# A change to a kernel

A Trainium2 kernel in Tile. Each change is traced through the code before it is run; then its result is given, and at the end why.

## The inputs

From the reference program:

~~~python
D_MODEL = 2048
BATCH = 1
SEQ = 256
DEPTH = 2
N_A_LAYERS = DEPTH // 2
N_B_LAYERS = DEPTH - N_A_LAYERS
SSM_GROUP = 16
SSM_GROUPS = D_MODEL // SSM_GROUP
SSM_STATE = 64
SCAN_CHUNK = 128
HEAD_DIM = 128
N_HEADS = D_MODEL // HEAD_DIM
DILATION_CFG = ((128, 1), (512, 4), (2048, 16))
N_GROUPS = len(DILATION_CFG)
ATTN_BLOCK = 128
D_FF = -(-8 * D_MODEL // (3 * 256)) * 256
EPS = 1e-6
kernel_name = 'yoco_s5_dilated_window_hybrid'
_drawn_inputs = setup_inputs
def setup_inputs(seed: int = 0) -> dict:
    key = jax.random.key(seed)
    ks = jax.random.split(key, 24)
    f32 = jnp.float32
    d = D_MODEL
    qkv_w = N_HEADS * HEAD_DIM
    nrm = lambda k, shape, scale: jax.random.normal(k, shape, f32) * scale
    n_idx = jnp.arange(SSM_STATE, dtype=f32)
    x = jax.random.normal(ks[0], (BATCH, SEQ, d), f32)
    mix_norm = 1.0 + nrm(ks[1], (DEPTH, d), 0.02)
    ffn_norm = 1.0 + nrm(ks[2], (DEPTH, d), 0.02)
    ssm_a_re = -0.5 + nrm(ks[3], (N_A_LAYERS, SSM_GROUPS, SSM_STATE), 0.01)
    ssm_a_im = math.pi * n_idx + nrm(ks[4], (N_A_LAYERS, SSM_GROUPS, SSM_STATE), 0.01)
    ssm_log_dt = jax.random.uniform(ks[5], (N_A_LAYERS, SSM_GROUPS), f32, math.log(1e-3), math.log(1e-1))
    ssm_b_re = nrm(ks[6], (N_A_LAYERS, SSM_GROUPS, SSM_STATE, SSM_GROUP), SSM_GROUP ** -0.5)
    ssm_b_im = nrm(ks[7], (N_A_LAYERS, SSM_GROUPS, SSM_STATE, SSM_GROUP), SSM_GROUP ** -0.5)
    ssm_c_re = nrm(ks[8], (N_A_LAYERS, SSM_GROUPS, SSM_GROUP, SSM_STATE), SSM_STATE ** -0.5)
    ssm_c_im = nrm(ks[9], (N_A_LAYERS, SSM_GROUPS, SSM_GROUP, SSM_STATE), SSM_STATE ** -0.5)
    ssm_d = nrm(ks[10], (N_A_LAYERS, d), 1.0)
    w_glu = nrm(ks[11], (N_A_LAYERS, d, 2 * d), d ** -0.5)
    kv_norm = 1.0 + nrm(ks[12], (d,), 0.02)
    w_kv = nrm(ks[13], (d, 2 * qkv_w), d ** -0.5)
    k_norm = 1.0 + nrm(ks[14], (HEAD_DIM,), 0.02)
    w_q = nrm(ks[15], (N_B_LAYERS, d, N_GROUPS * qkv_w), d ** -0.5)
    q_norm = 1.0 + nrm(ks[16], (N_B_LAYERS, N_GROUPS, HEAD_DIM), 0.02)
    w_o = nrm(ks[17], (N_B_LAYERS, qkv_w, d), qkv_w ** -0.5)
    w_gate_up = nrm(ks[18], (DEPTH, d, 2 * D_FF), d ** -0.5)
    w_down = nrm(ks[19], (DEPTH, D_FF, d), D_FF ** -0.5)
    return {'x': x, 'mix_norm': mix_norm, 'ffn_norm': ffn_norm,
            'ssm_a_re': ssm_a_re, 'ssm_a_im': ssm_a_im, 'ssm_log_dt': ssm_log_dt,
            'ssm_b_re': ssm_b_re, 'ssm_b_im': ssm_b_im, 'ssm_c_re': ssm_c_re, 'ssm_c_im': ssm_c_im,
            'ssm_d': ssm_d, 'w_glu': w_glu, 'kv_norm': kv_norm, 'w_kv': w_kv, 'k_norm': k_norm,
            'w_q': w_q, 'q_norm': q_norm, 'w_o': w_o, 'w_gate_up': w_gate_up, 'w_down': w_down}
def setup_inputs(seed=0):
    import zlib
    import numpy as np
    out = dict(_drawn_inputs(seed))
    spreads = {}
    factors = {'mix_norm': 5.224,
     'ffn_norm': 2.847,
     'ssm_a_re': 8.0,
     'kv_norm': 6.842,
     'k_norm': 8.0,
     'q_norm': 8.0}
    for name, (base, spread) in spreads.items():
        noise = np.random.default_rng([zlib.crc32(name.encode()), seed]).standard_normal(out[name].shape)
        drawn = base * np.exp(spread * noise) if base else spread * noise
        out[name] = jnp.asarray(drawn.astype(out[name].dtype))
    for name, factor in factors.items():
        out[name] = (out[name] * factor).astype(out[name].dtype)
    return out
~~~

## The kernel

This version passes the check below.

~~~python
import math
from contextlib import ExitStack
import numpy as np
import concourse.bacc as bacc
import concourse.bass as bass
import concourse.tile as tile
from concourse import bass_utils, mybir
from concourse._compat import with_exitstack
FP32 = mybir.dt.float32
F32R = mybir.dt.float32r
I32 = mybir.dt.int32
AF = mybir.ActivationFunctionType
ALU = mybir.AluOpType
AX = mybir.AxisListType
PSUM = bass.MemoryType.PSUM
P = 128
D = 2048
SEQ = 256
KT = 16
DFF = 5632
NF = DFF // 512
NH = 16
HD = 128
NG = 3
GI = 16
NS = 64
EPS = 1e-6
SM_SCALE = float(HD) ** -0.5
BIG = 1e30
MAGIC = 12582912.0
LOG2E = 1.4426950408889634
LN2_HI = 0.693359375
LN2_LO = -2.12194440e-4
TWO_PI_1 = 6.28125
TWO_PI_2 = 0.0019350051879882812
TWO_PI_3 = 2.0 * math.pi - TWO_PI_1 - TWO_PI_2
SIN_C = [-1.66666666e-01, 8.33333133e-03, -1.98408945e-04, 2.75266386e-06, -2.39095852e-08]
COS_C = [-4.99999995e-01, 4.16666407e-02, -1.38884035e-03, 2.47618853e-05, -2.60770891e-07]
EXP_C = [1.0 / math.factorial(k) for k in range(8)]
NW = 17
NP = 20
NL = 10
NV = 10
NC = 0
NG_ = (11,)
NA = 60
NY = 6
NH_ = ((15, 17, 12, 18), (12, 12, 12, 12), (15, 15, 15, 15), (0, 0, 0, 0))
SPN = (6, 6, 4, 0)
class InOrder:
    def __init__(self, tc, engine):
        self.tc, self.engine = tc, engine
    def __getattr__(self, name):
        call = getattr(self.engine, name)
        return lambda *a, **k: self.tc.keep_in_program_order(call(*a, **k))
class Net:
    def __init__(self, ctx, tc, io):
        self.ctx, self.tc, self.nc, self.io = ctx, tc, tc.nc, io
        nc = self.nc
        self.const = ctx.enter_context(tc.tile_pool(name="const", bufs=1))
        self.xres = ctx.enter_context(tc.tile_pool(name="xres", bufs=2))
        self.act = ctx.enter_context(tc.tile_pool(name="act", bufs=6))
        self.ps_mm = ctx.enter_context(tc.tile_pool(name="ps_mm", bufs=4, space=PSUM))
        self.ps_tr = ctx.enter_context(tc.tile_pool(name="ps_tr", bufs=2, space=PSUM))
        self.ps_ms = ctx.enter_context(tc.tile_pool(name="ps_ms", bufs=2, space=PSUM))
        self.ident = self.const.tile([P, P], FP32, name="ident")
        self.mhalf = self.const.tile([P, 8], FP32, name="mhalf")
        nc.gpsimd.memset(self.mhalf, -0.5)
        self.now, self.todo = 0, {}
    def alloc_x(self):
        t = [self.xres.tile([P, 4, 512], FP32, name="xr", tag="xr") for _ in range(2)]
        self.x = [[t[th][:, nb] for nb in range(4)] for th in range(2)]
    def act_tile(self):
        return self.act.tile([P, 8, 2, SEQ], F32R, name="actt", tag="actt")
    def act_raw(self, shape):
        return self.act.tile(shape, FP32, name="actr", tag="actt")
    def open_weights(self):
        tc = self.tc
        self.wraw = self.ctx.enter_context(tc.tile_pool(name="wraw", bufs=3, side="right", reuse_waits="tile"))
        self.wsp = self.ctx.enter_context(tc.tile_pool(name="wsp", bufs=3, side="right", reuse_waits="tile"))
    def load_chunk(self, src):
        raw = self.wraw.tile([P, 4, 512], FP32, name="raw")
        self.nc.sync.dma_start(out=raw, in_=src)
        return raw
    def split(self, raw, half, scalar=None, vector=None):
        r = raw[:, 2 * half:2 * half + 2]
        hi = self.wsp.tile([P, 2, 512], F32R, name="whi")
        lo = self.wsp.tile([P, 2, 512], F32R, name="wlo")
        (scalar or self.nc.scalar).copy(out=hi, in_=r)
        (vector or self.nc.vector).tensor_tensor(out=lo, in0=r, in1=hi.bitcast(FP32), op=ALU.subtract)
        return [(hi[:, k], lo[:, k]) for k in range(2)]
    def warm(self, n, src, tensor):
        ps = self.ps_tr.tile([P, P], FP32, name="tr")
        for _ in range(n):
            tensor.matmul(ps, lhsT=src, rhs=src, start=True, stop=True)
    def open_block(self, n):
        return [[self.ps_mm.tile([P, 512], FP32, name="mm") for _ in range(2)], 0, n]
    def products(self, blk, ws, lhs, tensor=None):
        ps, k, n = blk
        matmul = (tensor or self.nc.tensor).matmul
        for hi, lo in ws:
            a = lhs[k]
            for th in range(2):
                ts = slice(th * P, (th + 1) * P)
                matmul(ps[th], lhsT=a[:, 0, ts], rhs=hi, start=(k == 0), stop=False)
                matmul(ps[th], lhsT=a[:, 0, ts], rhs=lo, start=False, stop=False)
                matmul(ps[th], lhsT=a[:, 1, ts], rhs=hi, start=False, stop=(k == n - 1))
            k += 1
        blk[1] = k
    def feed(self, blk, src, lhs):
        raw = self.load_chunk(src)
        for ws in [self.split(raw, half) for half in range(2)]:
            self.products(blk, ws, lhs)
            for f in self.todo.pop(self.now, ()):
                f()
            self.now += 1
    def defer(self, n, f):
        self.todo.setdefault(self.now + n, []).append(f)
    def flush(self):
        for t in sorted(self.todo):
            for f in self.todo.pop(t):
                f()
    def block(self, srcs, lhs):
        blk = self.open_block(4 * len(srcs))
        for src in srcs:
            self.feed(blk, src, lhs)
        return blk[0]
    def residual(self, nb, ps, dst=None):
        nc = self.nc
        for th in range(2):
            nc.vector.tensor_tensor(out=(self.x[th][nb] if dst is None else dst[th]),
                                    in0=self.x[th][nb], in1=ps[th], op=ALU.add)
    def stats_begin(self):
        self.ss = [self.const.tile([P, 4], FP32, name=f"ss{th}", tag=f"ss{th}", bufs=2) for th in range(2)]
    def stats(self, work, nb):
        nc = self.nc
        for th in range(2):
            junk = work.tile([P, 512], FP32, name="junk")
            nc.scalar.activation(out=junk, in_=self.x[th][nb], func=AF.Square,
                                 accum_out=self.ss[th][:, nb:nb + 1])
    def stats_end(self):
        nc = self.nc
        rs = []
        for th in range(2):
            m = self.const.tile([P, 1], FP32, name=f"m{th}", tag=f"m{th}", bufs=2)
            r = self.const.tile([P, 1], FP32, name=f"r{th}", tag=f"r{th}", bufs=2)
            nc.vector.tensor_reduce(out=m, in_=self.ss[th], axis=AX.X, op=ALU.add)
            nc.vector.tensor_scalar(out=m, in0=m, scalar1=1.0 / D, scalar2=EPS, op0=ALU.mult, op1=ALU.add)
            nc.gpsimd.tensor_tensor(out=r, in0=m, in1=self.mhalf[:, 0:1], op=ALU.pow)
            rs.append(r)
        return rs
    def xT_part(self, nb, sets):
        nc = self.nc
        for kp in range(2):
            ps = self.ps_tr.tile([P, 2, SEQ], FP32, name="tr")
            for k in range(2):
                for th in range(2):
                    c = (2 * kp + k) * P
                    nc.tensor.transpose(out=ps[:, k, th * P:(th + 1) * P], in_=self.x[th][nb][:, c:c + P],
                                        identity=self.ident)
            for k in range(2):
                kt = 4 * nb + 2 * kp + k
                for gains, lhs in sets:
                    a, g = lhs[kt], gains[:, kt:kt + 1]
                    nc.scalar.activation(out=a[:, 0], in_=ps[:, k], func=AF.Copy, scale=g)
                    nc.vector.scalar_tensor_tensor(out=a[:, 1], in0=ps[:, k], scalar=g,
                                                   in1=a[:, 0].bitcast(FP32), op0=ALU.mult, op1=ALU.subtract)
    def new_lhs(self):
        t = [self.act_tile() for _ in range(2)]
        return [t[k // 8][:, k % 8] for k in range(KT)]
    def gain_tile(self, name):
        t = self.const.tile([P, KT], FP32, name=name)
        self.nc.sync.dma_start(out=t, in_=self.io[name])
        return t
    def s5_glu(self):
        tc, nc, io = self.tc, self.nc, self.io
        late = tc.alloc_tile_pool(name="s5late", bufs=1)
        early = tc.alloc_tile_pool(name="s5early", bufs=1, side="right")
        V = nc.vector
        T, A, G, W = (InOrder(tc, e) for e in (nc.tensor, nc.scalar, nc.gpsimd, nc.vector))
        xc = self.act_raw([P, 32, 2, 4, GI])
        spp = early.tile([P, 3, 64], FP32, name="spp")
        nc.sync.dma_start(out=spp, in_=io["sp"])
        pairs = early.tile([P, P], FP32, name="pairs")
        nc.sync.dma_start(out=pairs, in_=io["pairs"])
        for q in range(2):
            nc.sync.dma_start(out=xc[:, 16 * q:16 * q + 16], in_=io["x_c"][:, 16 * q:16 * q + 16])
        masks = late.tile([P, 2], FP32, name="masks")
        nc.sync.dma_start(out=masks, in_=io["masks"])
        nc.sync.dma_start(out=self.ident, in_=io["ident"])
        def tl(nm, n=64, dt=FP32):
            return early.tile([P, n], dt, name=nm)
        def ts(out, i, s1, s2, o0, o1=None):
            if o1 is None:
                V.tensor_scalar(out=out, in0=i, scalar1=s1, scalar2=None, op0=o0)
            else:
                V.tensor_scalar(out=out, in0=i, scalar1=s1, scalar2=s2, op0=o0, op1=o1)
        def stt(out, i, s, j, o0, o1):
            V.scalar_tensor_tensor(out=out, in0=i, scalar=s, in1=j, op0=o0, op1=o1)
        def tt(out, i, j, o, eng=None):
            (eng or V).tensor_tensor(out=out, in0=i, in1=j, op=o)
        def exp(out, x, nm):
            t, n, e = tl(nm + "t"), tl(nm + "n"), tl(nm + "e", 64, I32)
            ts(x, x, -87.0, 88.0, ALU.max, ALU.min)
            ts(t, x, LOG2E, MAGIC, ALU.mult, ALU.add)
            ts(n, t, -MAGIC, None, ALU.add)
            stt(x, n, -LN2_HI, x, ALU.mult, ALU.add)
            stt(x, n, -LN2_LO, x, ALU.mult, ALU.add)
            ts(e, n, float(2 ** 23), float(127 * 2 ** 23), ALU.mult, ALU.add)
            ts(t, x, EXP_C[7], None, ALU.mult)
            for k in range(6, 0, -1):
                stt(t, t, EXP_C[k], x, ALU.add, ALU.mult)
            stt(out, t, 1.0, e.bitcast(FP32), ALU.add, ALU.mult)
        ub = [self.act_raw([P, 16, 2, 2, NS])]
        mt = self.act_raw([P, 4, 64, GI])
        sts = [self.act_raw([P, NS, 2, 32]) for _ in range(2)]
        ub.append(self.act_raw([P, 16, 2, 2, NS]))
        G.memset(mt[:, 0:3], 0.0)
        for st in sts:
            G.memset(st[:, 0], 0.0)
        state = {0: (sts[0], 0), 1: (sts[1], 0), 2: (sts[1], 16), 3: (sts[0], 16)}
        gps = {}
        def gain(qr):
            bt = early.tile([P, 2, 16, GI], FP32, name="bt", tag="bt", bufs=1)
            nc.sync.dma_start(out=bt, in_=io["b"][:, :, 16 * qr:16 * qr + 16])
            gb = early.tile([P, 16, GI], FP32, name="gb", bufs=2)
            nc.sync.dma_start(out=gb, in_=io["gain_b"][:, 16 * qr:16 * qr + 16])
            if qr < 2:
                g = early.tile([P, 2, 16, 4, GI], FP32, name="gp", tag="gp", bufs=2)
            else:
                g = self.xres.tile([P, 2, 16, 4, GI], FP32, name="gp", tag="xr")
            tt(g[:, :, :, 3], bt, gb.unsqueeze(1).broadcast_to([P, 2, 16, GI]), ALU.mult, G)
            gps[qr] = g
        def c_load(qr):
            ct = late.tile([P, 2, 16, GI], FP32, name="ct", tag="fd", bufs=4)
            nc.sync.dma_start(out=ct, in_=io["c"][:, :, 16 * qr:16 * qr + 16])
            return ct
        gain(0)
        cts = {qr: c_load(qr) for qr in range(4)}
        ds = late.tile([P, 2, 64], FP32, name="ds")
        dmask = late.tile([P, GI], FP32, name="dmask")
        nc.sync.dma_start(out=ds, in_=io["dsk"])
        nc.sync.dma_start(out=dmask, in_=io["dmask"])
        ssc = early.tile([P, 2, 4], FP32, name="ssc")
        for q in range(2):
            for s in range(4):
                junk = early.tile([P, 32, GI], FP32, name="xjunk", tag="gt", bufs=4)
                A.activation(out=junk, in_=xc[:, 16 * q:16 * q + 16, :, s].rearrange("p j x i -> p (j x) i"),
                             func=AF.Square, accum_out=ssc[:, q, s:s + 1])
        ps = self.ps_ms.tile([P, 4], FP32, name="ms")
        for q in range(2):
            T.matmul(ps, lhsT=pairs, rhs=ssc[:, q], start=(q == 0), stop=(q == 1))
        rc = early.tile([P, 4], FP32, name="rc")
        self.warm(NW, pairs, T)
        lr, dt, mag = tl("lr"), tl("dt"), tl("mag")
        li = spp[:, 1]
        ldt = tl("ldt")
        V.tensor_copy(out=ldt, in_=spp[:, 2])
        exp(dt, ldt, "e1")
        ang, q, sn, cs = tl("ang"), tl("q"), tl("sn"), tl("cs")
        tt(ang, li, dt, ALU.mult)
        ts(q, ang, 1.0 / (2.0 * math.pi), MAGIC, ALU.mult, ALU.add)
        ts(q, q, -MAGIC, None, ALU.add)
        stt(ang, q, -TWO_PI_1, ang, ALU.mult, ALU.add)
        stt(ang, q, -TWO_PI_2, ang, ALU.mult, ALU.add)
        stt(ang, q, -TWO_PI_3, ang, ALU.mult, ALU.add)
        ts(ang, ang, 0.5, None, ALU.mult)
        tt(q, ang, ang, ALU.mult)
        for dst, cc in ((sn, SIN_C), (cs, COS_C)):
            ts(dst, q, cc[4], None, ALU.mult)
            for k in range(3, -1, -1):
                stt(dst, dst, cc[k], q, ALU.add, ALU.mult)
        stt(sn, sn, 1.0, ang, ALU.add, ALU.mult)
        ts(cs, cs, 1.0, None, ALU.add)
        xr = tl("xr")
        ts(lr, spp[:, 0], -1e-4, None, ALU.min)
        tt(xr, lr, dt, ALU.mult)
        exp(mag, xr, "e2")
        lam = early.tile([P, 2, 64], FP32, name="lam")
        t1, t2 = tl("t1"), tl("t2")
        stt(t1, sn, 2.0, cs, ALU.mult, ALU.mult)
        tt(lam[:, 1], t1, mag, ALU.mult)
        stt(t2, sn, -2.0, sn, ALU.mult, ALU.mult)
        stt(lam[:, 0], t2, 1.0, mag, ALU.add, ALU.mult)
        def form(nm, z, eng=V):
            f = late.tile([P, 2, 2, 64], FP32, name=nm)
            eng.tensor_copy(out=f[:, 0, 0], in_=z[:, 0])
            eng.tensor_copy(out=f[:, 1, 1], in_=z[:, 0])
            eng.tensor_copy(out=f[:, 1, 0], in_=z[:, 1])
            eng.tensor_scalar(out=f[:, 0, 1], in0=z[:, 1], scalar1=-1.0, scalar2=None, op0=ALU.mult)
            return f
        def cmul(out, f, z, eng=V):
            pr = early.tile([P, 2, 2, 64], FP32, name="pr", tag="gprv", bufs=1)
            tt(pr, f, z.unsqueeze(1).broadcast_to([P, 2, 2, 64]), ALU.mult, eng)
            tt(out, pr[:, :, 0], pr[:, :, 1], ALU.add, eng)
        pf = [form("pf1", lam, W)]
        W.tensor_scalar(out=rc, in0=ps, scalar1=1.0 / D, scalar2=EPS, op0=ALU.mult, op1=ALU.add)
        G.tensor_tensor(out=rc, in0=rc, in1=self.mhalf[:, 0:4], op=ALU.pow)
        pw = [lam]
        def power(eng=V):
            k = len(pf) + 1
            z = early.tile([P, 2, 64], FP32, name=f"pw{k}")
            cmul(z, pf[0], pw[-1], eng)
            pw.append(z)
            pf.append(form(f"pf{k}", z, eng))
        power(W)
        power(W)
        def scale_x(h):
            for s in range(4):
                v = xc[:, 16 * h:16 * h + 16, :, s].rearrange("p j x i -> p (j x) i")
                A.activation(out=v, in_=v, func=AF.Copy, scale=rc[:, s:s + 1])
        def build_u(h):
            for q4 in range(4):
                ps = (self.ps_tr.tile([P, 4, 2, NS], FP32, name="tr") if q4 < 2 else
                      self.ps_ms.tile([P, 4, 2, NS], FP32, name="ms"))
                for j in range(4):
                    for y in range(2):
                        src = xc[64 * h:64 * h + 64, 2 * (4 * q4 + j) + y].rearrange("p x s i -> p (x s i)")
                        T.transpose(out=ps[:, j, y], in_=src,
                                    identity=self.ident[64 * h:64 * h + 64, 64 * h:64 * h + 64])
                for xx in range(2):
                    A.activation(out=ub[h][:, 4 * q4:4 * q4 + 4, :, xx], in_=ps, func=AF.Copy,
                                 scale=masks[:, xx:xx + 1])
        gts = {}
        def taps(qr, eng, nm):
            mo = 16 * qr
            g = gps[qr]
            b = g[:, :, :, 3]
            for s in range(2, -1, -1):
                f = pf[2 - s][:, :, :, mo:mo + 16]
                for k in range(2):
                    pr = early.tile([P, 2, 16, GI], FP32, name="gpr", tag="gpr" + nm, bufs=1)
                    tt(pr, f[:, k].unsqueeze(3).broadcast_to([P, 2, 16, GI]), b, ALU.mult, eng)
                    tt(g[:, k, :, s], pr[:, 0], pr[:, 1], ALU.add, eng)
        def taps_T(qr):
            g = gps[qr]
            gts[qr] = []
            for j2 in range(4):
                gtt = early.tile([P, 2, 2, P], FP32, name="gt", tag="gt", bufs=4)
                gts[qr].append(gtt)
                ps = self.ps_tr.tile([P, 2, 2, P], FP32, name="tr")
                for j in range(2):
                    for ri in range(2):
                        T.transpose(out=ps[:, j, ri],
                                    in_=g[:, ri, 4 * j2 + 2 * j:4 * j2 + 2 * j + 2].rearrange("p x s i -> p (x s i)"),
                                    identity=self.ident)
                A.copy(out=gtt, in_=ps)
        def inject(qr):
            st, mo = state[qr]
            for j2 in range(4):
                ps = self.ps_mm.tile([P, 2, 2, 2, NS], FP32, name="mm")
                for j in range(2):
                    ju = (qr % 2) * 8 + 2 * j2 + j
                    for ri in range(2):
                        for y in range(2):
                            T.matmul(ps[64 * y:64 * y + 64, j, ri],
                                     lhsT=gts[qr][j2][:, j, ri, 64 * y:64 * y + 64],
                                     rhs=ub[qr // 2][:, ju, y].rearrange("p x c -> p (x c)"),
                                     start=True, stop=True)
                for j in range(2):
                    m0 = mo + 4 * j2 + 2 * j
                    A.copy(out=st[:, 1:64, :, m0:m0 + 2].rearrange("p c r m -> p r m c"),
                           in_=ps[:, j, :, :, 0:63])
        cp = late.tile([P, 2, 64, GI], FP32, name="cp")
        cf = late.tile([P, 2, 2, 64], FP32, name="cform")
        def coefs():
            den, nr = tl("den"), tl("nr")
            ni = lam[:, 1]
            yield lambda: tt(t1, lr, lr, ALU.mult, W)
            yield lambda: tt(t2, li, li, ALU.mult, W)
            yield lambda: W.tensor_scalar(out=nr, in0=lam[:, 0], scalar1=-1.0, scalar2=None, op0=ALU.add)
            yield lambda: tt(den, t1, t2, ALU.add, W)
            yield lambda: tt(t1, nr, lr, ALU.mult, W)
            yield lambda: tt(t2, ni, li, ALU.mult, W)
            yield lambda: W.reciprocal(out=den, in_=den)
            yield lambda: tt(t1, t1, t2, ALU.add, W)
            yield lambda: tt(t2, nr, li, ALU.mult, W)
            yield lambda: tt(cf[:, 0, 0], t1, den, ALU.mult, W)
            yield lambda: tt(t1, ni, lr, ALU.mult, W)
            yield lambda: W.tensor_scalar(out=cf[:, 1, 1], in0=cf[:, 0, 0], scalar1=-1.0, scalar2=None,
                                          op0=ALU.mult)
            yield lambda: tt(t1, t2, t1, ALU.subtract, W)
            yield lambda: tt(cf[:, 0, 1], t1, den, ALU.mult, W)
            yield lambda: W.tensor_copy(out=cf[:, 1, 0], in_=cf[:, 0, 1])
        def cmulb(out, f, src, nm, eng):
            pr = (early.tile([P, 2, 16, GI], FP32, name="gpr", tag="gprv", bufs=1) if eng is W else
                  late.tile([P, 2, 16, GI], FP32, name="fpr", bufs=1))
            yield lambda: tt(pr, f.unsqueeze(3).broadcast_to([P, 2, 16, GI]), src, ALU.mult, eng)
            yield lambda: tt(out, pr[:, 0], pr[:, 1], ALU.add, eng)
        def build_c(qr, eng, nm):
            mo = 16 * qr
            for k in range(2):
                yield from cmulb(cp[:, k, mo:mo + 16], cf[:, k, :, mo:mo + 16], cts[qr], nm, eng)
        def m_operand(qr, j4):
            m0 = 16 * qr + 8 * j4
            cb = early.tile([P, 2, 4, 2, 32], FP32, name="cb", tag="cb", bufs=2)
            src = cp[:, :, m0:m0 + 8].rearrange("p r (j x) o -> p r j (x o)", x=2)
            for y in range(2):
                A.activation(out=cb[:, :, :, y], in_=src, func=AF.Copy, scale=masks[:, y:y + 1])
            return cb
        def build_m(qr, cbs):
            ps = self.ps_ms.tile([P, 8, 2, 2, GI], FP32, name="ms")
            for j in range(8):
                for ri in range(2):
                    T.matmul(ps[:, j], lhsT=gps[qr][:, ri, 2 * j:2 * j + 2].rearrange("p x s i -> p (x s i)"),
                             rhs=cbs[j // 4][:, ri, j % 4].rearrange("p y c -> p (y c)"),
                             start=(ri == 0), stop=(ri == 1))
            return ps
        def store_m(qr, ps):
            mo = 16 * qr
            for xx in range(2):
                r = slice(64 * xx, 64 * xx + 64)
                A.copy(out=mt[r, 3, mo:mo + 16].rearrange("p (j y) o -> p j y o", y=2), in_=ps[r, :, :, xx])
        def finish_m(qr):
            mo = 16 * qr
            dst = mt[:, 3, mo:mo + 16]
            dsm = late.tile([P, 16, GI], FP32, name="dsm")
            tt(dsm, ds[:, 0, mo:mo + 16].unsqueeze(2).broadcast_to([P, 16, GI]),
               dmask.unsqueeze(1).broadcast_to([P, 16, GI]), ALU.mult, G)
            tt(dst, dst, dsm, ALU.add, G)
            for t in range(3):
                n = 16 * (t + 1)
                for xx in range(2):
                    nc.sync.dma_start(out=mt[64 * xx:64 * xx + n, t, mo:mo + 16],
                                      in_=mt[64 * xx + 64 - n:64 * xx + 64, 3, mo:mo + 16])
        def scan(nm, st, c0, m0, w, eng):
            f = pf[3][:, :, :, m0:m0 + w]
            pr = late.tile([P, 2, 2, w], FP32, name="spr" + nm)
            sm = late.tile([P, 2, w], FP32, name="ssm" + nm)
            def step(c):
                h, v = st[:, c, :, c0:c0 + w], st[:, c + 1, :, c0:c0 + w]
                yield lambda: tt(pr, f, h.unsqueeze(1).broadcast_to([P, 2, 2, w]), ALU.mult, eng)
                yield lambda: tt(sm, pr[:, :, 0], pr[:, :, 1], ALU.add, eng)
                yield lambda: tt(v, v, sm, ALU.add, eng)
            for c in range(63):
                yield from step(c)
        def run(n, *its):
            for _ in range(n):
                for it in its:
                    op = next(it, None)
                    if op is not None:
                        op()
        fds = {}
        def powers(qr, eng, nm):
            mo = 16 * qr
            if qr < 2:
                fds[qr] = [late.tile([P, 2, 16, GI], FP32, name="fd", tag="fd", bufs=4) for _ in range(4)]
            else:
                buf = self.xres.tile([P, 4, 2, 16, GI], FP32, name="fdx", tag="xr")
                fds[qr] = [buf[:, t] for t in range(4)]
            for t in range(4):
                for k in range(2):
                    yield from cmulb(fds[qr][t][:, k], pf[t][:, :, k, mo:mo + 16], cp[:, :, mo:mo + 16], nm, eng)
        fb = {}
        def spread(qr):
            bd = [late.tile([P, 2, 2, 4, 8, GI], FP32, name="fbd", tag="fbd", bufs=2) for _ in range(2)]
            fb[qr] = bd
            for j4 in range(2):
                for t in range(4):
                    for y in range(2):
                        yield lambda j4=j4, t=t, y=y: A.activation(
                            out=bd[j4][:, y, :, t], in_=fds[qr][t][:, :, 8 * j4:8 * j4 + 8], func=AF.Copy,
                            scale=masks[:, y:y + 1])
        def y_local(qr, j4, pool, nm):
            ps = pool.tile([P, 4, 4, 2, GI], FP32, name=nm)
            for j in range(4):
                jq = 4 * j4 + j
                for y in range(2):
                    for xx in range(2):
                        T.matmul(ps[64 * xx:64 * xx + 64, j, :, y],
                                 lhsT=ub[qr // 2][:, (qr % 2) * 8 + jq, y, xx],
                                 rhs=mt[:, :, 2 * (8 * qr + jq) + y],
                                 start=(j == 0 and y == 0), stop=False, skip_group_check=True)
            return ps
        def y_state(qr, j4, ps):
            st, mo = state[qr]
            for j in range(4):
                for ri in range(2):
                    for xx in range(2):
                        mq = 2 * (4 * j4 + j) + xx
                        T.matmul(ps[64 * xx:64 * xx + 64, j],
                                 lhsT=st[:, 0:64, ri, mo + mq],
                                 rhs=fb[qr][j4][:, :, ri, :, mq - 8 * j4].rearrange("p y t o -> p t y o"),
                                 start=False, stop=(ri == 1), skip_group_check=True)
            gm = late.tile([P, 4, 4, 2, GI], FP32, name="gm", tag="gm", bufs=2)
            A.activation(out=gm.rearrange("p t j y o -> p j t (y o)"),
                         in_=ps.rearrange("p j t y o -> p j t (y o)"), func=AF.Gelu_apprx_tanh)
            return gm
        def y_T(qr, j4, gm, gtile):
            pt = self.ps_tr.tile([P, 4, 2, NS], FP32, name="tr")
            for t in range(4):
                T.transpose(out=pt[:, t], in_=gm[:, t].rearrange("p j y o -> p (j y o)"), identity=self.ident)
            for xx in range(2):
                kt = 2 * (2 * (qr % 2) + j4) + xx
                hi = gtile[:, kt, 0].rearrange("p (c t) -> p t c", t=4)
                lo = gtile[:, kt, 1].rearrange("p (c t) -> p t c", t=4)
                A.copy(out=hi, in_=pt[:, :, xx])
                tt(lo, pt[:, :, xx], hi.bitcast(FP32), ALU.subtract, W)
        gain(1)
        for h in range(2):
            scale_x(h)
        taps(0, W, "v")
        power(W)
        build_u(0)
        taps_T(0)
        inject(0)
        taps(1, G, "g")
        gain(2)
        taps(2, G, "g")
        run(99, coefs())
        run(99, build_c(0, W, "v"))
        sa = scan("a", sts[0], 0, 0, 16, W)
        run(4, sa, build_c(1, W, "v"))
        gain(3)
        taps(3, G, "g")
        for qr in range(2, 4):
            run(99, build_c(qr, G, "g"))
        tt(ds[:, 0], ds[:, 0], ds[:, 1], ALU.mult, G)
        taps_T(1)
        build_u(1)
        inject(1)
        taps_T(2)
        inject(2)
        ms = {}
        for qr in range(4):
            ms[qr] = build_m(qr, [m_operand(qr, j4) for j4 in range(2)])
            if qr:
                store_m(qr - 1, ms[qr - 1])
            if qr == 0:
                taps_T(3)
                inject(3)
        store_m(3, ms[3])
        f0 = powers(0, G, "g")
        run(8, f0)
        finish_m(0)
        finish_m(1)
        run(8, f0)
        finish_m(2)
        finish_m(3)
        run(16, powers(1, G, "g"))
        run(16, spread(0))
        sb = scan("b", sts[1], 0, 16, 32, W)
        sc = scan("c", sts[0], 16, 48, 16, W)
        for qr in (2, 3):
            run(16, powers(qr, G, "g"))
        warm = late.tile([P, 1], FP32, name="warm")
        A.activation(out=warm, in_=masks[:, 0:1], func=AF.Gelu_apprx_tanh)
        run(NA - 4, sa)
        early.release()
        self.open_weights()
        yl = {0: [y_local(0, j4, self.ps_mm, "mm") for j4 in range(2)]}
        for i in range(3 * 63 - NA - NL):
            run(1, sa, sb)
            if i * NC // (3 * 63 - NA) != (i + 1) * NC // (3 * 63 - NA):
                run(1, sc)
        gtile = [self.act_tile() for _ in range(2)]
        lhs = [gtile[k // 8][:, k % 8] for k in range(KT)]
        order = [(blk, nb, c) for c in range(4) for blk, nb in ((0, 4), (1, 0))]
        blks, raws, ws = {}, {}, {}
        def prepare(i):
            if i < 16:
                blk, nb, c = order[i // 2]
                if i % 2 == 0:
                    raws[i // 2] = self.load_chunk(io["w_glu"][nb, c])
                ws[i] = self.split(raws[i // 2], i % 2, A, G if i in NG_ else W)
        for i in range(2):
            prepare(i)
        run(NL, sa, sb)
        self.warm(NV, self.ident, T)
        gms = [y_state(0, j4, yl[0][j4]) for j4 in range(2)]
        run(NP, sb, sc)
        for j4 in range(2):
            y_T(0, j4, gms[j4], gtile[0])
            run(NY, sb, sc)
        for qr in range(4):
            nxt = spread(qr + 1) if qr < 3 else iter(())
            for h in range(4):
                i = 4 * qr + h
                prepare(i + 2)
                b = order[i // 2][0]
                if b not in blks:
                    blks[b] = self.open_block(KT)
                if h == 3 and qr < 3:
                    run(999, sb if qr < 2 else sc)
                    gms = [y_state(qr + 1, j4, yl[qr + 1][j4]) for j4 in range(2)]
                for k, w in enumerate(ws.pop(i)):
                    self.products(blks[b], [w], lhs, T)
                    if h == 3 and qr < 3:
                        y_T(qr + 1, k, gms[k], gtile[(qr + 1) // 2])
                run(SPN[h], nxt)
                run(NH_[qr][h], sb, sc)
                if h == 1 and qr < 3:
                    yl[qr + 1] = [y_local(qr + 1, j4, self.ps_ms, "ms") for j4 in range(2)]
        gb0, vb0 = blks[0], blks[1]
        late.release()
        with tc.tile_pool(name="glu", bufs=2, reuse_waits="tile") as work:
            gains = {n: self.gain_tile(n) for n in ("g_ffn0", "g_mix1", "g_kv", "g_ffn1")}
            self.alloc_x()
            for th in range(2):
                for nb in range(4):
                    nc.sync.dma_start(out=self.x[th][nb], in_=io["x_t"][th][:, nb * 512:(nb + 1) * 512])
            self.stats_begin()
            for nb in range(4):
                ps = gb0[0] if nb == 0 else self.block([io["w_glu"][4 + nb, c] for c in range(4)], lhs)
                sg = []
                for th in range(2):
                    s = work.tile([P, 512], FP32, name="sg", bufs=4)
                    nc.scalar.activation(out=s, in_=ps[th], func=AF.Sigmoid)
                    sg.append(s)
                ps = vb0[0] if nb == 0 else self.block([io["w_glu"][nb, c] for c in range(4)], lhs)
                for th in range(2):
                    nc.vector.tensor_tensor(out=sg[th], in0=ps[th], in1=sg[th], op=ALU.mult)
                    nc.vector.tensor_tensor(out=self.x[th][nb], in0=self.x[th][nb], in1=sg[th], op=ALU.add)
                self.stats(work, nb)
                if nb == 0:
                    nxt = [(gains["g_ffn0"], self.new_lhs())]
                self.xT_part(nb, nxt)
            return [l for _, l in nxt], self.stats_end(), gains
    def ffn(self, layer, lhs, rs, nxt=None, out=None):
        nc, io = self.nc, self.io
        with self.tc.tile_pool(name=f"ffn{layer}", bufs=2, reuse_waits="tile") as work:
            rr = None
            for phase, fbs in enumerate((range(0, 6), range(6, NF))):
                hts = {}
                for f in fbs:
                    sg, hh = [], []
                    ps = self.block([io["w_gu"][layer, f, c] for c in range(4)], lhs)
                    for th in range(2):
                        s = work.tile([P, 512], FP32, name="sg", bufs=4)
                        nc.scalar.activation(out=s, in_=ps[th], func=AF.Silu, scale=rs[th])
                        sg.append(s)
                    ps = self.block([io["w_gu"][layer, NF + f, c] for c in range(4)], lhs)
                    for th in range(2):
                        nc.vector.scalar_tensor_tensor(out=sg[th], in0=ps[th], scalar=rs[th], in1=sg[th],
                                                       op0=ALU.mult, op1=ALU.mult)
                    i = f - fbs[0]
                    if i % 2 == 0:
                        ht = self.act_tile()
                    for kp in range(2):
                        pt = self.ps_tr.tile([P, 2, SEQ], FP32, name="tr")
                        for k in range(2):
                            for th in range(2):
                                c = (2 * kp + k) * P
                                nc.tensor.transpose(out=pt[:, k, th * P:(th + 1) * P], in_=sg[th][:, c:c + P],
                                                    identity=self.ident)
                        k0 = 4 * (i % 2) + 2 * kp
                        nc.scalar.copy(out=ht[:, k0:k0 + 2, 0], in_=pt)
                        nc.vector.tensor_tensor(out=ht[:, k0:k0 + 2, 1], in0=pt,
                                                in1=ht[:, k0:k0 + 2, 0].bitcast(FP32), op=ALU.subtract)
                    for k in range(4):
                        hts[4 * i + k] = ht[:, 4 * (i % 2) + k]
                last = phase == 1
                if last and out is None:
                    self.stats_begin()
                    nxt = [(g, self.new_lhs()) for g in nxt]
                for nb in range(4):
                    ps = self.block([io["w_down"][layer, nb, f] for f in fbs], hts)
                    if last and out is not None:
                        for th in range(2):
                            o = work.tile([P, 512], FP32, name="o")
                            nc.vector.tensor_tensor(out=o, in0=self.x[th][nb], in1=ps[th], op=ALU.add)
                            nc.scalar.dma_start(out=out[th][:, nb * 512:(nb + 1) * 512], in_=o)
                    else:
                        self.residual(nb, ps)
                    if last and out is None:
                        self.stats(work, nb)
                        self.xT_part(nb, nxt)
            if out is None:
                return [l for _, l in nxt], self.stats_end()
    def attention(self, kvl, ql, rs, gain):
        nc, io, tc = self.nc, self.io, self.tc
        work = tc.alloc_tile_pool(name="attn", bufs=2, reuse_waits="tile")
        dm0 = work.tile([P, NG, P], FP32, name="dm0", bufs=1)
        dm1 = work.tile([P, NG, SEQ], FP32, name="dm1", bufs=1)
        hg = work.tile([P, 4], FP32, name="hg", bufs=1)
        nc.sync.dma_start(out=dm0, in_=io["dist0"])
        nc.sync.dma_start(out=dm1, in_=io["dist1"])
        nc.sync.dma_start(out=hg, in_=io["headg"])
        r2 = []
        for th in range(2):
            t = work.tile([P, 1], FP32, name=f"r2{th}", bufs=1)
            nc.vector.tensor_scalar(out=t, in0=rs[th], scalar1=rs[th], scalar2=1.0 / HD, op0=ALU.mult, op1=ALU.mult)
            r2.append(t)
        def head_norm(ps):
            ssq = work.tile([P, 2, 4], FP32, name="ssq")
            sc = work.tile([P, 2, 4], FP32, name="sc")
            ns = []
            for th in range(2):
                sq = work.tile([P, 4, HD], FP32, name="sq", bufs=1)
                nc.scalar.activation(out=sq, in_=ps[th].rearrange("p (h e) -> p h e", h=4), func=AF.Square)
                nc.vector.tensor_reduce(out=ssq[:, th], in_=sq, axis=AX.X, op=ALU.add)
                nc.vector.tensor_scalar(out=ssq[:, th], in0=ssq[:, th], scalar1=r2[th], scalar2=EPS,
                                        op0=ALU.mult, op1=ALU.add)
            nc.gpsimd.tensor_tensor(out=sc, in0=ssq, in1=self.mhalf.rearrange("p (a b) -> p a b", a=2), op=ALU.pow)
            for th in range(2):
                nc.vector.tensor_scalar(out=sc[:, th], in0=sc[:, th], scalar1=rs[th], scalar2=None, op0=ALU.mult)
                qs = work.tile([P, 4, HD], FP32, name="qs", bufs=2)
                nc.vector.tensor_tensor(out=qs, in0=ps[th].rearrange("p (h e) -> p h e", h=4),
                                        in1=sc[:, th].unsqueeze(2).broadcast_to([P, 4, HD]), op=ALU.mult)
                ns.append(qs)
            return ns
        def heads_T(ns, hp):
            pt = self.ps_tr.tile([P, 2, SEQ], FP32, name="tr")
            for hh in range(2):
                for th in range(2):
                    nc.tensor.transpose(out=pt[:, hh, th * P:(th + 1) * P], in_=ns[th][:, 2 * hp + hh],
                                        identity=self.ident)
            return pt
        kT = self.act_raw([P, NH, SEQ])
        vv = self.act_raw([P, 2, D])
        def k_T(ns, nb, hp):
            pt = heads_T(ns, hp)
            h = 4 * nb + 2 * hp
            nc.scalar.activation(out=kT[:, h:h + 2], in_=pt, func=AF.Copy, scale=hg[:, 3:4])
        for nb in range(4):
            ps = self.block([io["w_kv"][nb, c] for c in range(4)], kvl)
            ns = head_norm(ps)
            for hp in range(2):
                self.defer(2 + hp, lambda ns=ns, nb=nb, hp=hp: k_T(ns, nb, hp))
        for nb in range(4):
            ps = self.block([io["w_kv"][4 + nb, c] for c in range(4)], kvl)
            for th in range(2):
                nc.scalar.activation(out=vv[:, th, nb * 512:(nb + 1) * 512], in_=ps[th], func=AF.Copy,
                                     scale=rs[th])
        oT = self.new_lhs()
        qT, pps, pTs = {}, {}, {}
        def q_T(ns, b, hp):
            pt = heads_T(ns, hp)
            if hp == 0:
                qT[b] = work.tile([P, 4, SEQ], FP32, name="qT", bufs=4)
            for k in range(2):
                u = 2 * hp + k
                g = (4 * b + u) % NG
                nc.scalar.activation(out=qT[b][:, u], in_=pt[:, k], func=AF.Copy, scale=hg[:, g:g + 1])
        def scores(h, th):
            us = [NG * h + g for g in range(NG)]
            q = [qT[u // 4][:, u % 4] for u in us]
            cs = [-(2.0 ** (-8.0 * (u + 1) / (NG * NH))) / SM_SCALE for u in us]
            n = P * (th + 1)
            sc = work.tile([P, NG, n], FP32, name=f"s{th}", bufs=1)
            dm = dm0 if th == 0 else dm1
            if th == 0:
                pa = self.ps_tr.tile([P, NG, P], FP32, name="tr")
                pss = [pa[:, g] for g in range(NG)]
            else:
                pa = self.ps_ms.tile([P, 2, SEQ], FP32, name="ms")
                pb = self.ps_ms.tile([P, SEQ], FP32, name="ms")
                pss = [pa[:, 0], pa[:, 1], pb]
            for g in range(NG):
                nc.tensor.matmul(pss[g], lhsT=q[g][:, th * P:(th + 1) * P], rhs=kT[:, h, 0:n],
                                 start=True, stop=True)
            for g in range(NG):
                nc.vector.scalar_tensor_tensor(out=sc[:, g], in0=dm[:, g], scalar=cs[g], in1=pss[g],
                                               op0=ALU.mult, op1=ALU.add)
            mx = work.tile([P, 1], FP32, name="mx")
            nc.vector.tensor_reduce(out=mx, in_=sc.rearrange("p g n -> p (g n)"), axis=AX.X, op=ALU.max)
            nc.vector.tensor_scalar(out=mx, in0=mx, scalar1=-SM_SCALE, scalar2=None, op0=ALU.mult)
            z = work.tile([P, 1], FP32, name="z")
            nc.scalar.activation(out=sc, in_=sc, func=AF.Exp, scale=SM_SCALE, bias=mx, accum_out=z)
            nc.vector.reciprocal(out=z, in_=z)
            pr = work.tile([P, n], FP32, name=f"p{th}", bufs=2)
            nc.scalar.activation(out=pr, in_=sc[:, 0], func=AF.Copy, scale=z)
            for g in range(1, NG):
                nc.vector.scalar_tensor_tensor(out=pr, in0=sc[:, g], scalar=z, in1=pr,
                                               op0=ALU.mult, op1=ALU.add)
            pps[h, th] = pr
        def p_T(h):
            pp = [pps.pop((h, th)) for th in range(2)]
            pt = self.ps_tr.tile([P, 3, P], FP32, name="tr")
            nc.tensor.transpose(out=pt[:, 0], in_=pp[0], identity=self.ident)
            nc.tensor.transpose(out=pt[:, 1], in_=pp[1][:, 0:P], identity=self.ident)
            nc.tensor.transpose(out=pt[:, 2], in_=pp[1][:, P:SEQ], identity=self.ident)
            pTs[h] = work.tile([P, 3, P], FP32, name="pT", bufs=1)
            nc.scalar.copy(out=pTs[h], in_=pt)
        def values(h):
            pT = pTs.pop(h)
            po = self.ps_ms.tile([P, SEQ], FP32, name="ms")
            nc.tensor.matmul(po, lhsT=vv[:, 0, h * HD:(h + 1) * HD], rhs=pT[:, 0:2].rearrange("p a b -> p (a b)"),
                             start=True, stop=False)
            nc.tensor.matmul(po[:, P:SEQ], lhsT=vv[:, 1, h * HD:(h + 1) * HD], rhs=pT[:, 2],
                             start=False, stop=True)
            a = oT[h]
            nc.scalar.copy(out=a[:, 0], in_=po)
            nc.vector.tensor_tensor(out=a[:, 1], in0=po, in1=a[:, 0].bitcast(FP32), op=ALU.subtract)
        NQ = NG * 4
        QD, HD0, SP, S1, PT, PV = (2, 1), (5, 3), (4, 3), 1, 5, 7
        free = self.now
        for b in range(NQ):
            ps = self.block([io["w_q"][b, c] for c in range(4)], ql)
            ns = head_norm(ps)
            end = b == NQ - 1
            for hp in range(2):
                self.defer(QD[end] + hp, lambda ns=ns, b=b, hp=hp: q_T(ns, b, hp))
            for h in range((4 * b) // NG, (4 * b + 4) // NG):
                at = max(free, self.now + HD0[end])
                free = at + (SP[1] if b >= NQ - 2 else SP[0])
                for d, f in ((0, lambda h: scores(h, 0)), (S1, lambda h: scores(h, 1)), (PT, p_T), (PV, values)):
                    self.defer(at + d - self.now, lambda f=f, h=h: f(h))
        blks = [self.open_block(NH) for _ in range(2)]
        for c in range(3):
            for nb in range(2):
                self.feed(blks[nb], io["w_o"][nb, c], oT)
        self.flush()
        self.stats_begin()
        nxt = (gain, self.new_lhs())
        for nb in range(4):
            if nb < 2:
                self.feed(blks[nb], io["w_o"][nb, 3], oT)
                ps = blks[nb][0]
            else:
                ps = self.block([io["w_o"][nb, c] for c in range(4)], oT)
            self.residual(nb, ps)
            for th in range(2):
                junk = work.tile([P, 512], FP32, name="sq", tag="sq", bufs=1)
                nc.scalar.activation(out=junk, in_=self.x[th][nb], func=AF.Square,
                                     accum_out=self.ss[th][:, nb:nb + 1])
            self.xT_part(nb, [nxt])
        rs = self.stats_end()
        work.release()
        return nxt[1], rs
@with_exitstack
def yoco_kernel(ctx: ExitStack, tc: tile.TileContext, io: dict):
    net = Net(ctx, tc, io)
    (l0,), rs, gains = net.s5_glu()
    (kvl, ql), rs = net.ffn(0, l0, rs, nxt=[gains["g_kv"], gains["g_mix1"]])
    l1, rs = net.attention(kvl, ql, rs, gains["g_ffn1"])
    net.ffn(1, l1, rs, out=io["out"])
def _chunks(w):
    k, n = w.shape
    return np.ascontiguousarray(w.reshape(k // 512, 4, P, n // 512, 512).transpose(3, 0, 2, 1, 4))
def _layouts(x, mix_norm, ffn_norm, ssm_a_re, ssm_a_im, ssm_log_dt, ssm_b_re, ssm_b_im, ssm_c_re, ssm_c_im,
             ssm_d, w_glu, kv_norm, w_kv, k_norm, w_q, q_norm, w_o, w_gate_up, w_down):
    f = np.float32
    ca = np.ascontiguousarray
    def gmaj(a):
        r = a.reshape((32, 2, 2) + a.shape[1:])
        return r
    def pstate(a):
        return gmaj(a).transpose(1, 3, 0, 2).reshape(P, 64)
    ldt = np.broadcast_to(ssm_log_dt[0][:, None], (128, NS))
    sp = np.stack([pstate(ssm_a_re[0]), pstate(ssm_a_im[0]), pstate(ldt)], axis=1)
    def pb(a):
        return gmaj(a).transpose(1, 3, 0, 2, 4).reshape(P, 64, GI)
    b = np.stack([pb(ssm_b_re[0]), pb(ssm_b_im[0])], axis=1)
    cT = [ssm_c_re[0].transpose(0, 2, 1), ssm_c_im[0].transpose(0, 2, 1)]
    c = np.stack([pb(t) for t in cT], axis=1)
    pairs = np.tile(np.eye(NS, dtype=f), (2, 2))
    gm = mix_norm[0].reshape(32, 2, 2, GI)
    gain_b = np.broadcast_to(gm.transpose(1, 0, 2, 3)[:, None], (2, NS, 32, 2, GI)).reshape(P, 64, GI)
    def xrow(a):
        r = a.reshape(32, 2, 2, GI).transpose(2, 3, 0, 1).reshape(2, 1, GI, 64)
        return np.broadcast_to(r, (2, 4, GI, 64)).reshape(P, 64)
    dsk = np.stack([xrow(ssm_d[0]), xrow(mix_norm[0])], axis=1)
    dmask = np.zeros((2, 4, GI, GI), f)
    dmask[:, 3] = np.eye(GI, dtype=f)
    dmask = dmask.reshape(P, GI)
    rows = np.arange(P)
    masks = np.stack([rows < 64, rows >= 64], axis=1).astype(f)
    x2 = x.reshape(SEQ, D)
    wg = w_glu[0].reshape(8, 4, 2, 2, GI, 2 * D).transpose(0, 3, 1, 2, 4, 5).reshape(D, 2 * D)
    t = np.arange(SEQ)[:, None]
    s = np.arange(SEQ)[None, :]
    dd = t - s
    oks = [(dd >= 0) & (dd <= 128), (dd >= 0) & (dd % 4 == 0), (dd >= 0) & (dd % 16 == 0)]
    dist = np.stack([np.where(o, dd, BIG) for o in oks], axis=1).astype(f)
    def gv(v):
        return ca(v.reshape(KT, P).T)
    return {
        "ident": np.eye(P, dtype=f),
        "sp": sp, "b": b, "c": c, "pairs": pairs, "gain_b": gain_b, "dsk": dsk, "dmask": dmask, "masks": masks,
        "x_c": x2.reshape(NS, 4, 2, 32, 32).reshape(NS, 4, 2, 32, 2, GI).transpose(2, 0, 3, 4, 1, 5).reshape(P, 32, 2, 4, GI), "x_t": x2.reshape(2, P, D),
        "g_ffn0": gv(ffn_norm[0]), "g_ffn1": gv(ffn_norm[1]), "g_mix1": gv(mix_norm[1]), "g_kv": gv(kv_norm),
        "headg": np.concatenate([q_norm[0], k_norm[None]], axis=0).T,
        "dist0": dist[:P, :, :P], "dist1": dist[P:],
        "w_glu": _chunks(wg), "w_kv": _chunks(w_kv), "w_q": _chunks(w_q[0].reshape(D, NG, NH, HD).transpose(0, 2, 1, 3).reshape(D, NG * NH * HD)), "w_o": _chunks(w_o[0]),
        "w_gu": np.stack([_chunks(w_gate_up[i]) for i in range(2)]),
        "w_down": np.stack([_chunks(w_down[i]) for i in range(2)]),
    }
def kernel(**inputs):
    arrays = {k: np.ascontiguousarray(v) for k, v in _layouts(**{k: np.asarray(v) for k, v in inputs.items()}).items()}
    nc = bacc.Bacc("TRN2", target_bir_lowering=False, num_devices=1)
    io = {k: nc.dram_tensor(k, v.shape, FP32, kind="ExternalInput").ap() for k, v in arrays.items()}
    out = nc.dram_tensor("out", (2, P, D), FP32, kind="ExternalOutput")
    io["out"] = out.ap()
    with tile.TileContext(nc) as tc:
        yoco_kernel(tc, io)
    res = bass_utils.run_bass_kernel_spmd(nc, [arrays], core_ids=[0])
    return res.results[0]["out"].reshape(1, SEQ, D)
~~~

## The check

Each version is built for the chip and then run in the instruction-level simulator with its race detector on. The run must end, and the outputs must be finite and agree with the reference within bounds. A version can fail by a data race, a semaphore race, a deadlock, NaN or inf, wrong values, a read of memory that it has not written, or a refusal by the build. The simulator fills memory that was never written with NaN and refuses most reads of bytes that still belong to an earlier tile. Tile gives a tile its slot at its first write; tiles of one tag take their slots in the order in which the code first writes them, while other ready work may be reordered; a deadlock over slots is found when the kernel is built.

## Change 1, to the kernel above

~~~diff
--- before.py
+++ after.py
@@ -521,6 +521,13 @@
         inject(1)
         taps_T(2)
         inject(2)
+        order = [(blk, nb, c) for c in range(4) for blk, nb in ((0, 4), (1, 0))]
+        gtile = [self.act_tile()]
+        room = gtile[0].bitcast(FP32).rearrange("p (a k) h t -> p a k (h t)", a=2)
+        raws = {}
+        for i in range(2):
+            raws[i] = room[:, i]
+            nc.sync.dma_start(out=raws[i], in_=io["w_glu"][order[i][1], order[i][2]])
         ms = {}
         for qr in range(4):
             ms[qr] = build_m(qr, [m_operand(qr, j4) for j4 in range(2)])
@@ -529,16 +536,12 @@
             if qr == 0:
                 taps_T(3)
                 inject(3)
-        store_m(3, ms[3])
-        f0 = powers(0, G, "g")
-        run(8, f0)
-        finish_m(0)
-        finish_m(1)
-        run(8, f0)
-        finish_m(2)
-        finish_m(3)
+        run(16, powers(0, G, "g"))
+        for qr in range(4):
+            finish_m(qr)
         run(16, powers(1, G, "g"))
         run(16, spread(0))
+        store_m(3, ms[3])
         sb = scan("b", sts[1], 0, 16, 32, W)
         sc = scan("c", sts[0], 16, 48, 16, W)
         for qr in (2, 3):
@@ -553,14 +556,13 @@
             run(1, sa, sb)
             if i * NC // (3 * 63 - NA) != (i + 1) * NC // (3 * 63 - NA):
                 run(1, sc)
-        gtile = [self.act_tile() for _ in range(2)]
+        gtile.insert(0, self.act_tile())
         lhs = [gtile[k // 8][:, k % 8] for k in range(KT)]
-        order = [(blk, nb, c) for c in range(4) for blk, nb in ((0, 4), (1, 0))]
-        blks, raws, ws = {}, {}, {}
+        blks, ws = {}, {}
         def prepare(i):
             if i < 16:
                 blk, nb, c = order[i // 2]
-                if i % 2 == 0:
+                if i % 2 == 0 and i > 2:
                     raws[i // 2] = self.load_chunk(io["w_glu"][nb, c])
                 ws[i] = self.split(raws[i // 2], i % 2, A, G if i in NG_ else W)
         for i in range(2):
~~~

### Trace

1. The hunks, in order.
 - Hunk 1, after `inject(2)`: `order` is moved up. `gtile = [self.act_tile()]` takes one tile of pool `act`, tag `actt`. `room` views it as FP32 [P, 2, 4, 512]. Two sync DMAs fill `raws[0]` and `raws[1]` from `w_glu`.
 - Hunk 2: `store_m(3, ms[3])` moves below `finish_m(0..3)`, `powers(1)` and `spread(0)`. `powers(0)` runs whole before every `finish_m`. Touches `mt[:, 3, 48:64]`, one `ps_ms` bank, and the A and G orders.
 - Hunk 3: `gtile.insert(0, self.act_tile())` makes the early tile `gtile[1]` and a new tile `gtile[0]`. `raws` is no longer reset. `prepare` loads a chunk only for even `i > 2`.

2. Shape of the room view. `act_tile` is [P, 8, 2, 256] F32R, 4096 words or 16 KiB per partition. `"p (a k) h t -> p a k (h t)"` with a=2 gives k=4 and (h t)=512, so `room[:, i]` is [P, 4, 512], the shape of `raw` in `load_chunk`. Its h and t are adjacent, so the merge is contiguous. The bitcast keeps 4-byte elements, and both DMA sides are FP32. `split` reads `raw[:, 2 * half:2 * half + 2]`, [P, 2, 512], matching `hi` and `lo`. This closes.

3. Indices. `order[0]` = (0, 4, 0) and `order[1]` = (1, 0, 0). The DMAs use `order[i][1], order[i][2]`, so they fetch `w_glu[4, 0]` and `w_glu[0, 0]`. `prepare(0)` and `prepare(1)` read `raws[0]`; `prepare(2)` and `prepare(3)` read `raws[1]`. At i=4, `i > 2` holds and `raws[2]` is loaded. At i=14 `raws[7]` is loaded. No key is missing, and the right chunk stands under each.

4. Slots of tag `actt`, `bufs=6`. The users in `s5_glu` are `xc`, `ub[0]`, `mt`, `sts[0]`, `sts[1]` and `ub[1]`: six tiles for six slots. The early tile is the seventh. Does a slot come free for it? The last read of `xc` is the transpose in `build_u(1)`, written before the new DMAs. Nothing after it names `xc`, so the early tile takes that slot. This allocation closes.

5. The new `gtile[0]` is the eighth tile of the tag. Its first write is in `y_T(0, 0, gms[0], gtile[0])`: `A.copy(out=hi, in_=pt[:, :, xx])`. Which of the six slots can be free by then?
 - The slot of `xc` holds the early tile, now `gtile[1]`. It is read as `raws[1]` by `prepare(2)` and `prepare(3)`, is written by `y_T(2, ...)`, and is read as `lhs[8..15]` by later products.
 - `ub[0]` is read in `y_local` through `ub[qr // 2]` for qr 0 and 1. `y_local(1, ...)` is written at qr=0, h=1.
 - `ub[1]` is read by `y_local(2, ...)` and `y_local(3, ...)`.
 - `mt` is read by every `y_local`, up to qr=3.
 - `sts[0]` serves states 0 and 3, and is read last by `y_state(3, ...)`.
 - `sts[1]` serves states 1 and 2, and is read last by `y_state(2, ...)`.
 So six live tiles fill six slots, and the seventh live tile has nowhere to go.

6. Can the earliest release come before that write by reordering? The earliest is `ub[0]`, after `y_local(1, j4)` for j4 = 0, 1. Its matmuls are issued through `T`, an `InOrder` wrapper, so they stay behind earlier `T` work. Trip i=0 runs `prepare(2)`, `open_block`, then `self.products(blks[b], [w], lhs, T)` for k = 0, 1, with `lhs[0]` and `lhs[1]`, which are `gtile[0][:, 0]` and `gtile[0][:, 1]`. Those matmuls read bytes that only `y_T(0, 0)` writes. Trip i=1 does the same with `lhs[2]` and `lhs[3]` (block 0), written by `y_T(0, 1)`. Only then comes `yl[qr + 1] = [y_local(...)]`.

7. The cycle: `A.copy` into `gtile[0]` waits for a slot; the slot waits for `ub[0]`'s release; that waits for `y_local(1, ...)` on T; that waits, in T's kept order, for the products of i=0; those wait for `A.copy` into `gtile[0]`. No edge depends on timing. The other releases lie later still on the same T order: `y_state(2)` and `y_state(3)` come at h=3 of qr=1 and qr=2.

8. Is the count consistent with the version that passed? There `gtile[0]` took the slot of `xc`, and `gtile[1]` was first written by `y_T(2, ...)` at qr=1, h=3. `y_local(1, ...)` had already been written at qr=0, h=1, so `ub[0]`'s slot was free. At most six tiles were live. The change puts `gtile[1]` in before `gtile[0]` and so makes seven live. The difference in the count is explained.

9. Hunk 2, the moved `store_m(3)`. Who writes `mt[:, 3, 48:64]` before `finish_m(3)`? `G.memset(mt[:, 0:3], 0.0)` leaves index 3 alone. `store_m(0..2)` run in the loop and cover columns 0 to 47. `finish_m(3)` does `tt(dst, dst, dsm, ALU.add, G)` with dst = `mt[:, 3, 48:64]`, then DMAs of rows of it into t = 0..2. The only writer of those columns, `store_m(3, ms[3])`, is now written after them. The add therefore reads bytes never written in this tile, and the later store overwrites the sum with values that lack the D term. This is a second certain fault, met only when the kernel executes.

10. The PSUM side of hunk 2. `ms[3]` holds one of two `ps_ms` slots longer. The next `ps_ms` tile is in `y_local(1, ...)`, after the store. `y_local(0, ...)` uses `ps_mm`. `store_m(3)` on A follows `spread(0)`, whose inputs come from G and neither need nor block the store. This closes.

11. `powers(0)` ahead of `finish_m`: it reads `cp` and `pf` and writes `fds[0]`, four tiles of tag `fd` with bufs=4. These need the `cts` tiles released, whose readers `build_c(0..3)` are written earlier. This closes. `wraw` sees two chunks fewer, which only relieves its slots.

12. Weighing. The slot cycle of steps 5 to 7 holds on every schedule and is found while the kernel is built. The unwritten read of step 9 is certain too, but would show only at execution, which is never reached. The forecast is that the build reports a deadlock over the `actt` slots.

Verdict before the run: it deadlocks (chance of passing: 2 in 100).

### Result

The version deadlocked.

~~~text
DeadlockException: Deadlock detected!
Tile raw_2038 (needed by I-2039, InstDMACopy from kernel.py::83) is waiting for a slot of tag 'raw' (without tag= or offset=, a tile's tag is its name) of pool 'wraw' (bufs=3); all of that tag's slots are held by raw_1692, raw_1816, raw_1922.
Tile xr_2329 (needed by I-2331, InstDMACopy from kernel.py::603) is waiting for a slot of tag 'xr' (without tag= or offset=, a tile's tag is its name) of pool 'xres' (bufs=2); all of that tag's slots are held by fdx_1001, fdx_1026.
Tile actt_1390 (needed by I-1513, InstTensorCopy from kernel.py::55) is waiting for a slot of tag 'actt' (without tag= or offset=, a tile's tag is its name) of pool 'act' (bufs=6); all of that tag's slots are held by actr_92, actr_93, actr_94, actr_95, actr_96, actt_716.
If the tiles on a line above must be live at the same time, raise bufs= for their tag or give some of them another tag.
  line 887, in kernel: with tile.TileContext(nc) as tc:
~~~

## Trying a fix

Steps 5 to 7 found it: `actt_1390` is the new `gtile[0]`, refused while `actr_92` to `actr_96` and `actt_716`, the early tile, hold all six slots. The early tile must be `gtile[0]`. Step 9's hidden fault needs `store_m(3, ms[3])` before `finish_m(3)`.

~~~diff
--- before.py
+++ after.py
@@ -538,9 +538,9 @@
                 inject(3)
         run(16, powers(0, G, "g"))
+        store_m(3, ms[3])
         for qr in range(4):
             finish_m(qr)
         run(16, powers(1, G, "g"))
         run(16, spread(0))
-        store_m(3, ms[3])
         sb = scan("b", sts[1], 0, 16, 32, W)
         sc = scan("c", sts[0], 16, 48, 16, W)
@@ -557,5 +557,5 @@
             if i * NC // (3 * 63 - NA) != (i + 1) * NC // (3 * 63 - NA):
                 run(1, sc)
-        gtile.insert(0, self.act_tile())
+        gtile.append(self.act_tile())
         lhs = [gtile[k // 8][:, k % 8] for k in range(KT)]
         blks, ws = {}, {}
~~~

`gtile[1]` is now first written by `y_T(2, ...)`, after `y_local(1, ...)` frees `ub[0]`. The new risk is overwriting a prefetched chunk. `y_T(0, ...)` writes k 0 to 3, the bytes of `raws[0]`, after `prepare(0)` and `prepare(1)`. `y_T(1, ...)` writes k 4 to 7, the bytes of `raws[1]`, after `prepare(2)` and `prepare(3)`. The store again precedes the add on the same columns. What remains is how the shared views are tracked, a small risk. Chance of passing: 91 in 100.

The patched version was refused by the build.

~~~text
DOES NOT COMPILE: [INTERNAL_ERROR] [NCC_INLA001] Unhandled exception with message: === BIR verification failed ===
Reason: Instruction output is consumed by FP32r matmult I-1556 but is not rounded to FP32r
Instruction: I-717
Opcode: DMACopy
Instruction Source: (DMACopy: I-717)Source Kernel "kernel:"File "kernel.py",line 530
Output index: 0
Argument AP:
Access Pattern: [[4096,128],[1,2048]]
Offset: 0
Memory Location: {actt_716}@SB<0,34080>(128x16384)#Internal DebugInfo: <actt_716||[128, 8, 2, 256]>
[cut]
~~~

### A second try, on top of the first

The slot deadlock of the first try is gone, but its patch fell short: it kept one tile for two roles, which the build refuses. `actt_716` is the early F32R tile. I-717 is the DMACopy of 2048 contiguous words per partition at offset 0, hence `raws[0]`, written unrounded through the FP32 `room` view. I-1556 is an FP32r matmult consuming that tile, likely in `products` through `lhs`. The message is cut, but the DMA into `room[:, 1]` has the same slip. Casting would lose the low part that `split` needs, so prefetch needs its own FP32 tile. With `y_local(1, ...)` left where it stands, that tile must also free its slot before `y_T(0, ...)` first writes `gtile[0]`. `prepare(0)` and `prepare(1)` finish `raws[0]`; `raws[1]` must move on-chip to `wraw`, whose slots the prefetch left empty.

~~~diff
--- before.py
+++ after.py
@@ -523,6 +523,5 @@
         inject(2)
         order = [(blk, nb, c) for c in range(4) for blk, nb in ((0, 4), (1, 0))]
-        gtile = [self.act_tile()]
-        room = gtile[0].bitcast(FP32).rearrange("p (a k) h t -> p a k (h t)", a=2)
+        room = self.act_raw([P, 2, 4, 512])
         raws = {}
         for i in range(2):
@@ -557,5 +556,6 @@
             if i * NC // (3 * 63 - NA) != (i + 1) * NC // (3 * 63 - NA):
                 run(1, sc)
-        gtile.append(self.act_tile())
+        raws[1] = self.load_chunk(raws[1])
+        gtile = [self.act_tile() for _ in range(2)]
         lhs = [gtile[k // 8][:, k % 8] for k in range(KT)]
         blks, ws = {}, {}
~~~

No DMA writes an F32R tile now. `room` takes the slot of `xc` and frees it after two splits and one copy, none of which needs `gtile[0]`. `gtile[1]` later takes the slot of `ub[0]`, so six tiles suffice. `wraw` holds one moved chunk and never more than its three slots, with no added space. The new risk is the SBUF-to-SBUF DMA, but `finish_m` already uses such copies, and both sides are FP32 [P, 4, 512]. Chance of passing: 90 in 100.

The patched version passed the check.

The run confirms that the patched version builds, ends and agrees with the reference; it was not run on a chip. The patch cures the slot cycle and the FP32r refusal. Both early loads stay, but `raws[1]` now needs a second DMA into `wraw`, and the early tile is no longer a `gtile`. So the first try's sentence that the early tile must be `gtile[0]` was too strong: it is enough here that it frees its slot before `gtile[0]` is first written. The slot deadlock that the second try speaks of was that of change 1; the first try had already removed it. The late place of `store_m(3, ms[3])` is given up. No run tested that move alone, so step 9's fault is not proven by a run.

## Why change 1 failed

The rule that decides is a slot at first write together with kept order on T, from the stated check and the code. The `raw` and `xr` waits are likely consequences, since A, also kept in order, is stuck before later `split` and `spread` reads. The passing kernel had no early tile: `gtile[0]` took the slot of `xc`, and `gtile[1]` was first written after the last read of `ub[0]`. The build stopped, so there is no program.

The first try uncovered a second fault. The build wants what a DMA from `w_glu` writes into a tile that an FP32r matmult reads to be rounded to FP32r. By the message it tied a DMA to that reader through the tile, although `y_T` writes those bytes between the load and the products. So this build does not let a DMA from `w_glu` put a raw chunk into an F32R tile, through an FP32 view, when FP32r matmults read that tile. The original was protected because its chunks sat in FP32 `raw` tiles and the `gtile` tiles were written only by the `A.copy` and `tt` of `y_T`.

The trace in hindsight. The forecast of a deadlock was right. Steps 5 to 7 decided it, and step 8 explains why the kernel before the change fitted its six slots. Step 12 names only the `actt` slots; the message also lists `raw` and `xr`.

Step 2 closed the `room` view on shape and element size alone. The first try's build then refused it, because F32R operands of a matmult carry a rounding rule too. The fault of step 9 follows from the printed code, but no run showed it: both tries had already put `store_m(3, ms[3])` before `finish_m(3)`, as the patched version does.

To carry over. When a tile of a full tag is made earlier to serve as a prefetch buffer, list the holders at the next tile's first write, and check that the earliest release does not stand, on an engine kept in program order, behind a reader of that next tile. Give raw FP32 data its own tile, not a view of one that FP32r matmuls read.
